# A change to a kernel

A Trainium2 kernel in Tile. Each change is traced through the code before it is run; then its result is given, and at the end why.

## The inputs

From the reference program:

~~~python
D_MODEL = 1024
BATCH = 1
SEQ = 512
DEPTH = 1
CTX_LEN = 256
GRID_W = 64
MIX_W = D_MODEL
A_W = MIX_W // 2
A_GROUPS = 4
A_GROUP_DIM = A_W // A_GROUPS
A_CHUNK = 128
ROWS_PER_CHUNK = A_CHUNK // GRID_W
B_W = MIX_W - A_W
B_HEADS = 4
B_HEAD_DIM = B_W // B_HEADS
CONV_K = 3
GDN_CHUNK = 64
N_EXPERTS = 16
EC_CAPACITY = 2
EXPERT_FF = 1024
N_MOD = 6
NORM_EPS = 1e-6
COL_QKV = 3 * B_W
N_STATE_COLS = COL_QKV + 4 * B_HEADS
COL_Z_END = N_STATE_COLS + B_W
IN_COLS = COL_Z_END + 2 * A_W
DEPTH_2 = 2
N_EVEN = (DEPTH_2 + 1) // 2
N_ODD = DEPTH_2 // 2
GROUP_WIDTH = D_MODEL // 2
RET_HEADS = 4
RET_HEAD_DIM = GROUP_WIDTH // RET_HEADS
RET_W = RET_HEADS * RET_HEAD_DIM
RET_THETA = 10000.0
DIFF_HEADS = 4
DIFF_HEAD_DIM = GROUP_WIDTH // (2 * DIFF_HEADS)
DIFF_V_DIM = 2 * DIFF_HEAD_DIM
DIFF_QK_W = 2 * DIFF_HEADS * DIFF_HEAD_DIM
DIFF_V_W = DIFF_HEADS * DIFF_V_DIM
ROPE_THETA = 500000.0
DIFF_ROT_DIM = DIFF_HEAD_DIM // 4
MLA_HEADS = 4
MLA_Q_RANK = 256
MLA_KV_RANK = 128
def setup_inputs(seed=0):
    out = dict(first_inputs(seed))
    for name, value in second_inputs(seed + 1).items():
        if name != "x":
            out[name + "_2"] = value
    return out
def setup_inputs(seed=0):
    import zlib
    import numpy as np
    out = dict(_drawn_inputs(seed))
    spreads = {}
    factors = {'ctx': 3.898,
     'c_ctx': 6.684,
     'norm1_g': 2.727,
     'norm2_g': 4.051,
     'gdn_norm_g': 5.444,
     'gm_norm_g': 5.178,
     'gm_bs': 3.136,
     'b_router': 8.0,
     'ev_lq1_2': 199.0,
     'ev_lk1_2': 6.641,
     'ev_lq2_2': 46.136,
     'ev_lk2_2': 36.112,
     'ev_subln_2': 8.0,
     'od_q_norm_2': 21.59,
     'od_w_uq_2': 4.67,
     'od_kv_norm_2': 23.032,
     'od_gla_w2_f_2': 4.531,
     'od_gla_w2_b_2': 4.426,
     'od_gla_norm_2': 127.049,
     'moe_b_grp_2': 8.0,
     'moe_b_exp_2': 8.0}
    for name, (base, spread) in spreads.items():
        noise = np.random.default_rng([zlib.crc32(name.encode()), seed]).standard_normal(out[name].shape)
        drawn = base * np.exp(spread * noise) if base else spread * noise
        out[name] = jnp.asarray(drawn.astype(out[name].dtype))
    for name, factor in factors.items():
        out[name] = (out[name] * factor).astype(out[name].dtype)
    return out
~~~

## The kernel

This version passes the check below. Parts that the changes do not touch are left out, as marked.

~~~python
import math
from contextlib import ExitStack
import numpy as np
import concourse.bass as bass
import concourse.tile as tile
from concourse import mybir
F32 = mybir.dt.float32
F32R = mybir.dt.float32r
I32 = mybir.dt.int32
AF = mybir.ActivationFunctionType
OP = mybir.AluOpType
AX = mybir.AxisListType
PSUM = bass.MemoryType.PSUM
T = 512
D = 1024
NT = T // 128
KD = D // 128
# ... lines 18 to 20 left out
GRP = 4
# ... lines 22 to 58 left out
def bc(ap, n, at=-1):
    nd = len(ap.shape)
    pos = nd if at == -1 else at
    idx = tuple([slice(None)] * pos + [None] + [slice(None)] * (nd - pos))
    v = ap[idx]
    shape = list(v.shape)
    shape[pos] = n
    return v.to_broadcast(shape)
class Kernel:
    def __init__(self, tc, I, out, dbg=None):
        self.tc, self.nc, self.I, self.out, self.dbg = tc, tc.nc, I, out, dbg or {}
        self.es = ExitStack()
        self.wslot = 0
        self.waiting, self.share = [], 2
        self.order = list(range(NSLOT))
    def timed(self):
        return self.tc.block(schedule_with_timeline_sim=True)
    def setup(self):
        tc, nc = self.tc, self.nc
        self.cp = self.es.enter_context(tc.tile_pool(name="consts", bufs=1))
# ... lines 79 to 87 left out
        self.mod2 = self.cp.tile([128, 2, KD], F32, name="mod2")
        self.mhalf = self.cp.tile([128, 32], F32, name="mhalf")
        nc.gpsimd.memset(self.mhalf, -0.5)
        self.cols, rows = {}, [("final", "final_norm_g", None)] + \
            [(n, n + "_2", l) for n, l in (("ln1_g", 0), ("ln1_b", 0), ("ln2_g", 0), ("ln2_b", 0), ("ln1_g", 1), ("ln1_b", 1))]
        self.ncol = self.cp.tile([128, len(rows) * KD], F32, name="ncol")
        with tc.tile_pool(name="set", bufs=1) as sp, tc.tile_pool(name="setps", bufs=1, space=PSUM) as ps:
# ... lines 95 to 112 left out
    def load_w(self, src, n):
        kt = src.shape[0] // 128
        per = SLOT // n
        out = []
        for k0 in range(0, kt, per):
            m = min(per, kt - k0)
            t = self.slot()[:, :m * n].rearrange("p (k n) -> p k n", k=m)
            self.nc.sync.dma_start(t, src[k0 * 128:(k0 + m) * 128].rearrange("(k p) n -> p k n", p=128))
            out += [t[:, i, :] for i in range(m)]
        return out
# ... lines 123 to 132 left out
        self.work = [[f[:, i * D:(i + 1) * D] for i in range(2)] for f in flat]
    def open_moe(self, rowscale=None):
# ... lines 135 to 143 left out
        self.gs = mp.tile([128, 4], F32, name="gs")
# ... lines 145 to 153 left out
        V = self.nc.vector
        for k in range(NT):
            V.tensor_tensor(self.S[g % 2][:, k].rearrange("p (e s) -> p e s", e=GRP), bc(self.c("slots"), GRP, 1),
                            bc(self.pos[:, k, g * GRP:(g + 1) * GRP], 64), OP.is_equal)
# ... lines 158 to 215 left out
        py = self.mps.tile([128, 512], F32, name="py", bufs=1)
# ... lines 217 to 247 left out
        V = self.nc.vector
# ... lines 249 to 252 left out
        V, A = nc.vector, nc.scalar
        V.tensor_tensor(self.Sx, bc(self.c("slots")[:, :32], NT, 1), bc(self.posx, 32), OP.is_equal)
# ... lines 255 to 299 left out
        py = self.mps.tile([128, 512], F32, name="pg", bufs=2)
# ... lines 301 to 313 left out
    def moe_loop(self, E, load, after, nb=None, rows=()):
# ... lines 315 to 318 left out
        tiles = [(tt, n) for tt in range(NT) for n in range(2)]
        def step(e, W, more=False, then=None):
            g, j, half = e // GRP, e % GRP, e % 2
# ... lines 322 to 363 left out
        for e in range(E):
            W = Ws[e % depth]
# ... lines 366 to 374 left out
            with tc.If(v > 0) as some:
# ... lines 376 to 381 left out
                with several.Else():
                    step(e, W, True, following)
            with some.Else():
                step(e, W, False, following)
        for tt, n in tiles:
# ... lines 387 to 406 left out
    def project_out(self, ps, tag, bufs, tt, lhs, W):
        for n in range(2):
            p = ps.tile([128, 512], F32, name=tag, bufs=bufs)
            for k in range(KD):
                self.nc.tensor.matmul(p, lhs(tt, k), W[k][:, n * 512:(n + 1) * 512], start=(k == 0), stop=(k == KD - 1))
            x = self.X[:, tt, n * 512:(n + 1) * 512]
            self.nc.vector.tensor_tensor(x, x, p, OP.add)
    def residual(self, rows, eng):
        g, b = self.affine
        for t, r in zip(rows, (g, b)):
            if r is not None:
                self.bcast_into(t, r)
                self.nc.scalar.activation(t, t, AF.Copy, scale=ALPHA)
        for tt in range(NT):
            x = self.X[:, tt]
            eng.tensor_tensor(x, x, rows[0], OP.mult)
            if b is not None:
# ... lines 424 to 430 left out
    def tokens2(self, l, ps, lhs, W):
        nc, tc, I = self.nc, self.tc, self.I
        self.open_tokens(512)
        mp = self.mp
        V, A = nc.vector, nc.scalar
        gcol, bcol = self.cols["ln1_g", l], self.cols["ln1_b", l]
# ... lines 437 to 444 left out
        wb = self.work[0][1][:, :KD * 36].rearrange("p (k n) -> p k n", k=KD)
# ... lines 446 to 453 left out
        for tt in range(NT):
            self.project_out(ps, "S", 4, tt, lhs, W)
            x = self.X[:, tt]
            self.layer_norm(x, x, mp)
            xt = self.work[1][tt % 2].rearrange("p (a b) -> p a b", a=KD)
            for hk in range(2):
                p = ps.tile([128, 512], F32, name="tr", bufs=2)
                for kk in range(4):
                    k = hk * 4 + kk
                    nc.tensor.transpose(p[:, kk * 128:(kk + 1) * 128], x[:, k * 128:(k + 1) * 128], self.c("ident"))
# ... lines 464 to 470 left out
    def router2(self, l):
        nc, tc, I = self.nc, self.tc, self.I
        self.open_moe()
        mp, mps = self.mp, self.mps
        E = 32
        V, A = nc.vector, nc.scalar
        lg = self.lg
        sm = lambda name, *s: mp.tile([128, NT] + list(s), F32, name=name)
        G = lg[:, :, 0:4]
# ... lines 480 to 497 left out
        V.tensor_scalar(M, rep, BIG, None, op0=OP.is_ge)
# ... lines 499 to 523 left out
        nbf = self.work[1][0][0:1, :E * 14].rearrange("p (e b) -> p e b", b=14)
        V.tensor_scalar(nbc, pc[0:1, 0:E], 1.0 / 32, -2.0, op0=OP.mult, op1=OP.add)
        V.tensor_tensor(nbf, bc(nbc, 14), bc(self.c("slots")[0:1, 0:14], E, 1), OP.is_gt)
# ... lines 527 to 529 left out
    def moe2(self, l):
        nc, I = self.nc, self.I
        def load(e):
            return (self.load_w(I["moe_w_gate_2"][l, e], 512), self.load_w(I["moe_w_up_2"][l, e], 512),
                    self.load_w(I["moe_w_down_2"][l, e], 1024))
        self.residual(self.work[1], nc.gpsimd)
        last = l == 1
        self.affine = (I["ln2_g_2"][l], I["ln2_b_2"][l])
        self.norm_cols = (self.cols["ln2_g", 0], self.cols["ln2_b", 0])
# ... lines 539 to 548 left out
    def late(self, pool, *names):
        out = []
        for n in names:
# ... lines 552 to 555 left out
            out.append(t)
# ... lines 557 to 559 left out
    def set_order(self, order):
        self.order, self.wslot = list(order), 0
# ... lines 562 to 567 left out
    def stream(self, pool, loads):
        self.loads, self.parts, self.split_pool = list(loads), [], pool
    def parts_ahead(self, count):
        while len(self.parts) < count and self.loads:
            load, n = self.loads[0]
            if not isinstance(load, list):
                load = load()
            w, rest = load[0], load[1:]
            self.loads[:1] = [(rest, n)] if rest else []
            self.parts.append(self.split_w(self.split_pool, w, n))
    def proj(self, banks, ah, al, token_major, ctx=None):
        nc = self.nc
        for k in range(KD):
            self.parts_ahead(3)
            wh, wl = self.parts.pop(0)
            for m in range(len(banks)):
                c = slice(m * 128, (m + 1) * 128)
# ... lines 585 to 593 left out
            self.fill(self.share)
    def fill(self, share):
        while share > 0 and self.waiting:
            n, f = self.waiting.pop(0)
            f()
            share -= n
    def mixer1(self):
        nc, tc, I = self.nc, self.tc, self.I
        V, A, G = nc.vector, nc.scalar, nc.gpsimd
        R = self.R
# ... lines 604 to 610 left out
        qT = R(8, 0, 2048).rearrange("p (h t) -> p h t", h=4)
# ... lines 612 to 617 left out
        self.m1 = m1 = {"uT": uT, "ybT": R(7, 0, 2048).rearrange("p (t h j) -> p t h j", t=4, h=4),
                        "gt1": R(5, 0, 1024), "gt2": R(5, 1024, 512)}
        self.set_order(range(8))
# ... lines 621 to 623 left out
        pp = e2.enter_context(tc.tile_pool(name="m1p", bufs=1))
        ps = e2.enter_context(tc.tile_pool(name="m1ps", bufs=1, space=PSUM))
# ... lines 626 to 636 left out
        lmod = lambda j: self.load_w(I["w_mod"][0, :, j * 512:(j + 1) * 512], 512)
        lkey = lambda r: self.load_w(I["w_in"][0, r * 512:r * 512 + 512, 512:1024], 512)
        wmod = {j: lmod(j) for j in (0, 2)}
# ... lines 640 to 648 left out
        turn = [0]
        def ptr(names=("tr",)):
            turn[0] += 1
            return ps.tile([128, 512], F32, name=names[turn[0] % len(names)], bufs=1)
# ... lines 653 to 656 left out
        cols = mp.tile([128, 100], F32, name="cols")
        A.activation(cols, p[:, :100], AF.Copy)
        scT = mp.tile([128, KD, 32], F32, name="scT")
        G.memset(scT, 0.0)
        for j in range(2):
            A.activation(scT[:, :, j], cols[:, 8 * j:8 * j + 8], AF.Silu)
        cw = cols[:, 40:76]
# ... lines 664 to 667 left out
        for i in (2, 3, 4, 5, 0, 1):
# ... lines 669 to 675 left out
            for hk in range(2):
                p = ptr(PJ)
                for kk in range(4):
                    k = hk * 4 + kk
                    nc.tensor.transpose(p[:, kk * 128:(kk + 1) * 128], xn[:, k * 128:(k + 1) * 128], ident)
# ... lines 681 to 686 left out
        def mod_cols(ps, pool, tag, j, W, out, bias):
            ms = self.mod_chunk(ps, pool, W, tag)
            p = ps.tile([128, 512], F32, **tag)
            for d in range(4):
                nc.tensor.matmul(p[:, 2 * d:2 * d + 2], ms[:, d * 128:(d + 1) * 128], self.c("sel2")[:, 0:2], start=(d == 0),
                                 stop=(d == 3), skip_group_check=True)
            n = out.shape[2]
            V.tensor_tensor(out, p[:, 0:8].rearrange("p (d j) -> p d j", j=2)[:, :, 0:n], bc(bias, n), OP.add)
        def inputs(i):
            for j in (i, 2 + i):
                mod_cols(ps, pp, {"name": "tr", "bufs": 1}, j, wmod[j], modc[:, 4 * j:4 * j + 4], cols[:, 24 + 4 * j:28 + 4 * j])
            sc = modc[:, 8 + 4 * i:12 + 4 * i]
            V.scalar_tensor_tensor(sc, sc, 1.0, bc(cols[:, 16 + 4 * i:20 + 4 * i], 2), op0=OP.add, op1=OP.mult)
# ... lines 700 to 705 left out
        wmod.update((j, lmod(j)) for j in (1, 3))
        Wk += lkey(1)
        self.set_order([2, 3, 0, 1])
        m6 = lambda n, *s: mp.tile([128, 6] + list(s), F32, name=n)
        Gc, neG, egl, ew, ct = m6("Gc", 8), m6("neG", 8), m6("egl", 8), m6("ew", 8), m6("ct", 8)
# ... lines 711 to 716 left out
        half = mp.tile([128, 32], F32, name="half")
        G.memset(half, 0.5)
# ... lines 719 to 735 left out
        win = lambda c0, n=512: self.load_w(I["w_in"][0, :, c0:c0 + n], n)
# ... lines 737 to 739 left out
        hd = lambda m: slice(m * 128, (m + 1) * 128)
        def after_ab():
# ... lines 742 to 760 left out
            V.tensor_tensor(ew, pG[:, 48:96].rearrange("p (t u) -> p t u", u=8), Gc, OP.subtract)
            A.activation(egl, pG[:, 48:96].rearrange("p (t u) -> p t u", u=8), AF.Exp)
            A.activation(ew, ew, AF.Exp)
# ... lines 764 to 767 left out
        def after_k():
            for m in range(4):
                norms(kTc[:, m], 256, lambda t: slice(t * 4 + m, t * 4 + m + 1))
                norms(kT[:, m], 512, lambda t: slice(8 + t * 4 + m, 9 + t * 4 + m))
            V.tensor_scalar(nkr, nmp[:, 0:24].rearrange("p (t h) -> p t h", h=4), 1e-6, None, op0=OP.add)
            V.reciprocal(rk2, nkr)
            G.tensor_tensor(nk.rearrange("p t h -> p (t h)"), nkr.rearrange("p t h -> p (t h)"), half[:, :24], OP.pow)
# ... lines 775 to 781 left out
        def after_q():
            for m in range(4):
                norms(qT[:, m], 512, lambda t: slice(24 + t * 4 + m, 25 + t * 4 + m))
# ... lines 785 to 812 left out
        def block_products(t):
            kt, tk = (kT, slice((t - 2) * 128, (t - 1) * 128)) if t >= 2 else (kTc, slice(t * 128, (t + 1) * 128))
            p = ptr().rearrange("p (h t) -> p h t", h=4)
            for h in range(4):
                nc.tensor.matmul(p[:, h], kt[:, h, tk], kt[:, h, tk], start=(h == 0), stop=True, skip_group_check=True)
            kk = pp.tile([128, 4, 128], F32, name="sqk", tag="vt", bufs=3)
            A.activation(kk, p, AF.Copy)
            kkd = mp.tile([128, 4, 32], F32, name="kkd", bufs=2)
            for q in range(4):
                r = slice(32 * q, 32 * q + 32)
                G.tensor_copy(kkd[r], kk[r, :, r])
            nc.sync.dma_start(mat(dK[16 * t:16 * t + 16]).rearrange("(h q) i j -> (q i) h j", q=4), kkd)
            nc.sync.dma_start(dP[128 * t:128 * t + 128], kk.rearrange("p h t -> p (h t)"))
        def substitution(b):
# ... lines 827 to 833 left out
            def start():
                for d in range(2):
                    dst = slice(d * o, d * o + o)
# ... lines 837 to 853 left out
            def part(out, x, y, i, c, j):
                w = tmp[:n, :i * c * j].rearrange("p (i c j) -> p i c j", i=i, c=c)
                V.tensor_tensor(w, bc(x, c, 2), bc(y, i, 1), OP.mult)
                V.tensor_reduce(out, w, AX.X, OP.add)
            turned = lambda ap: ap.rearrange("p c i -> p i c")
            lo, hi = slice(0, 8), slice(8, 16)
            def below(i, c):
                j = slice(c.start // 8 * 8, 16)
                part(turned(N3[:, c, 16 + i.start:16 + i.stop]), N3[:, 16 + i.start:16 + i.stop, j], X3[:, c, j],
                     i.stop - i.start, c.stop - c.start, j.stop - j.start)
            def corner(i, c):
                part(turned(X3[:, c, 16 + i.start:16 + i.stop]), turned(X3[:, 16:16 + i.stop, 16 + i.start:16 + i.stop]),
# ... lines 866 to 875 left out
            return [(0, start), (2, decay), (2, product)] + \
                [(0.4 + k * k / 240, lambda k=k: row(k)) for k in range(1, 16)] + \
                [(1.2, lambda i=i, c=c: below(i, slice(c, c + 4))) for c in (0, 4) for i in (lo, hi)] + \
                [(1.2, lambda c=c: below(slice(0, 16), slice(c, c + 4))) for c in (8, 12)] + \
                [(1.2, lambda a=a: corner(*a)) for i, n in ((lo, 2), (hi, 4)) for a in ((i, slice(16 * c // n, 16 * (c + 1) // n)) for c in range(n))] + \
                [(0.6, finish)]
        later = None
# ... lines 883 to 885 left out
        for what, c0 in blocks:
            if what == "ab":
# ... lines 888 to 893 left out
                later()
                later = None
# ... lines 896 to 899 left out
                first = substitution(0)
                for n, f in first[:3]:
                    f()
                self.waiting = [(1, lambda t=t: block_products(t)) for t in range(2, 6)] + \
                    [(1, lambda m=m: rows_k(m)) for m in range(4)] + first[3:]
# ... lines 905 to 907 left out
            if what == "k":
                self.waiting = [(6, lambda: None), (2, lambda: inputs(1))]
# ... lines 910 to 915 left out
            if what in "kqv":
                f0, dst, dstc = {"k": (4, kT, kTc), "v": (8, vT, vTc), "q": (0, qT, None)}[what]
                for m in range(4):
                    conv(B[m], 512, f0 + m, dst[:, m])
                    if dstc is not None and m % 2:
                        for i in (m - 1, m):
                            conv(pc[i], 256, f0 + i, dstc[:, i])
            if later:
                later()
            later = {"k": after_k, "v": after_v, "q": after_q}.get(what)
            if what == "v":
                self.waiting += substitution(1)
# ... lines 928 to 948 left out
            elif what == "u":
# ... lines 950 to 954 left out
                for gr in range(4):
                    A.activation(uT[:, gr], B[gr], AF.Gelu)
                    p = ptr(("tr", "pc0", "pc1"))
                    for t in range(NT):
                        c = slice(t * 128, (t + 1) * 128)
# ... lines 960 to 965 left out
            nc.sync.dma_start(self.dbg["uT"], uT)
        self.fill(1000)
        e2.close()
        e3 = ExitStack()
        gp = e3.enter_context(tc.tile_pool(name="gdn", bufs=1))
        e5 = ExitStack()
        gs = e5.enter_context(tc.tile_pool(name="gdnps", bufs=1, space=PSUM))
        O = self.X[:, :, 0:512].rearrange("p t (h d) -> p t h d", h=4)
        UF, T64 = [[], []], []
        for d in range(2):
            for j in range(3):
                UF[d].append(gp.tile([128, 4, 128], F32, name=f"uf{d}{j}"))
                G.memset(UF[d][j], 0.0)
            T64.append(gp.tile([128, 4, 64], F32, name=f"t64{d}"))
# ... lines 980 to 990 stand in the diff
        def build_T(t, d, j):
            lat = t >= 2
            tk = slice((t - 2) * 128, (t - 1) * 128) if lat else slice(t * 128, (t + 1) * 128)
            kt = kT if lat else kTc
            u0 = 4 * d
            gb, kk = gt("gb", 3), gt("kk", 3)
            fl = lambda x: x.rearrange("p h t -> p (h t)")
            r0 = 24 * d + 4 * t
            nc.sync.dma_start(fl(gb), dGr[r0:r0 + 4].rearrange("(o h) t -> o (h t)", o=1).to_broadcast([128, 512]))
            nc.sync.dma_start(fl(kk), dP[128 * t:128 * t + 128])
            ED = gt("ED")
            for h in range(4):
                V.scalar_tensor_tensor(ED[:, h], gb[:, h], Gc[:, t, u0 + h:u0 + h + 1], self.c("maskb" if d else "maskf"),
                                       op0=OP.subtract, op1=OP.min)
# ... lines 1005 to 1011 stand in the diff
            for h in range(4):
# ... lines 1013 to 1025 stand in the diff
            blocks = mat((dY if d else dX)[b][16 * u:16 * u + 16]).rearrange("(h q) i j -> q i h j", q=4)
# ... lines 1027 to 1032 stand in the diff
            nQ = sm("nQ")
            p = pJ()
            for a in (0, 64):
                for h in range(4):
                    nc.tensor.matmul(p[dst(a), h, :32], M3[src(a), h, dst(a)], Tc[src(a), h], start=(h == 0), stop=True,
# ... lines 1038 to 1044 stand in the diff
                    nc.tensor.matmul(p[dst(a), h, :32], Uf[dst(a), h, dst(a)], Pc[dst(a), h], start=(h == 0), stop=True,
                                     skip_group_check=True, tile_position=(dst(a).start, dst(a).start))
# ... lines 1047 to 1053 stand in the diff
                G.tensor_copy(T6[a + q:a + q + 32, :, q:q + 32], Tc[a + q:a + q + 32])
            G.tensor_copy(T6[dst(a), :, src(a).start - a:src(a).start - a + 32], nQ[dst(a)])
            o = 64 - a
            sA, sO = slice(a, a + 64), slice(o, o + 64)
            p = pJ()
            for h in range(4):
# ... lines 1060 to 1073 stand in the diff
            kt, ktk, vv = (kT, ktok, vn) if lat else (kTc, ktokc, vnc)
            hd = lambda h: slice(h * 128, (h + 1) * 128)
            u0 = 4 * d
            v4 = vv[:, ti].rearrange("p (h e) -> p h e", h=4)
            r = gt("r")
            if S[d] is not None:
                p = pS()
# ... lines 1081 to 1094 stand in the diff
                    nc.tensor.matmul(po[:, h], qg[:, h], S[d][:, h], start=(h == 0), stop=False, skip_group_check=True)
                for h in range(4):
                    nc.tensor.matmul(po[:, h], AT[:, h], vp[:, h], start=False, stop=True, skip_group_check=True)
                if ti in seen:
                    V.tensor_tensor(O[:, ti], O[:, ti], po, OP.add)
# ... lines 1100 to 1107 stand in the diff
            for h in range(4):
                if S[d] is None:
                    A.activation(Sn[:, h], p[:, h], AF.Copy)
                else:
                    V.scalar_tensor_tensor(Sn[:, h], S[d][:, h], egl[:, t, u0 + h:u0 + h + 1], p[:, h], op0=OP.mult, op1=OP.add)
# ... lines 1113 to 1119 stand in the diff
            V.tensor_tensor(st[:, 4:8], rq[:, t], rq[:, t], OP.mult)
            V.tensor_tensor(st[:, 0:4], st[:, 0:4], st[:, 4:8], OP.mult)
# ... lines 1122 to 1128 stand in the diff
            for h in range(4):
                nc.tensor.transpose(p[:, h], y[:, h], ident)
            A.activation(m1["ybT"][:, t], p, AF.Copy)
        gt2 = m1["gt2"]
        mtag = {"name": "pJ", "bufs": 3}
        def mod_row(j, W):
            ms = self.mod_chunk(gs, gp, W, mtag)
            br = gp.tile([128, 512], F32, name="br")
            nc.sync.dma_start(br, I["b_mod"][0:1, j * 512:(j + 1) * 512].to_broadcast([128, 512]))
            p = gs.tile([128, 512], F32, **mtag)
            nc.tensor.matmul(p, self.c("selb"), ms, start=True, stop=True)
            if j < 6:
                V.tensor_tensor(m1["gt1"][:, (j - 4) * 512:(j - 3) * 512], p, br, OP.add)
            else:
                r = slice(64 * (j - 10), 64 * (j - 10) + 64)
# ... lines 1144 to 1151 stand in the diff
                    P[t, n] = gs.tile([128, 512], F32, name="pA", bufs=2)
# ... lines 1153 to 1203 stand in the diff
        mp = self.mp
        E = 16
        wr = mp.tile([128, KD, E], F32, name="wr")
        nc.sync.dma_start(wr, I["w_router"][0].rearrange("(k p) n -> p k n", p=128))
        br = self.bcast_row(mp, "br", I["b_router"][0], E)
        self.gt2 = mp.tile([128, 512], F32, name="gt2")
        G.tensor_copy(self.gt2, m1["gt2"])
        self.mod = (self.mod2[:, 0], self.mod2[:, 1])
        pl = gs.tile([128, 512], F32, name="pJ", bufs=3)
        for i, t in enumerate(tiles):
# ... lines 1214 to 1223 stand in the diff
            for hk in range(2):
                q = gs.tile([128, 512], F32, name="pS", bufs=3)
                for kk in range(4):
                    k = hk * 4 + kk
                    nc.tensor.transpose(q[:, kk * 128:(kk + 1) * 128], f[:, k * 128:(k + 1) * 128], ident)
                for kk in range(4):
                    k = hk * 4 + kk
                    self.modulate(k, ft[:, k], q[:, kk * 128:(kk + 1) * 128])
            for k in range(KD):
                nc.tensor.matmul(pl[:, t * E:(t + 1) * E], ft[:, k], wr[:, k], start=(i == 0 and k == 0),
                                 stop=(k == KD - 1), skip_group_check=True)
            A.activation(self.xh[:, t], f, AF.Copy)
            V.tensor_tensor(self.xl[:, t], f, self.xh[:, t].bitcast(F32), OP.subtract)
        self.lg = mp.tile([128, NT, E], F32, name="lg")
        V.tensor_tensor(self.lg, pl[:, :NT * E].rearrange("p (t e) -> p t e", t=NT), bc(br, NT, 1), OP.add)
        e5.close()
        es.close()
        self.set_order([8, 9, 10, 11, 0, 1, 2, 3, 4, 5, 6, 7])
    def mod_chunk(self, ps, pool, W, tag):
        nc = self.nc
        p = ps.tile([128, 512], F32, **tag)
        for i in range(2):
            for q in range(4):
                nc.tensor.matmul(p[32 * q:32 * q + 32], self.scT[:, 2 * q + i], W[2 * q + i], start=(i == 0), stop=(i == 1),
# ... lines 1248 to 1251 left out
    def router1(self):
        nc = self.nc
        V, A = nc.vector, nc.scalar
# ... lines 1255 to 1257 left out
        E = 16
        sm = lambda name, *s: mp.tile([128, NT] + list(s), F32, name=name)
# ... lines 1260 to 1270 left out
        cur = self.work[0][0][:E, :T]
        A.activation(cur, pt[:E], AF.Copy)
        top = mp.tile([E, 8], F32, name="top")
        for r in range(8):
            V.max(top, cur)
            V.match_replace(cur, top, cur, -1.0)
        msk = self.work[0][1][:E].rearrange("p (a t) -> p a t", a=2)
        V.tensor_scalar(msk[:, 0], cur, 0.0, None, op0=OP.is_lt)
# ... lines 1279 to 1286 left out
    def moe1(self):
        I = self.I
        def load(e):
            return tuple(self.load_w(I[n][0, e], 1024) for n in ("w_gate", "w_up", "w_down"))
        def after(tt):
            st = self.mp.tile([128, 2], F32, name="rms", bufs=2)
            self.rms_norm(self.X[:, tt], self.X[:, tt], self.work[1][tt % 2], st)
        self.moe_loop(16, load, after)
        self.affine = (I["final_norm_g"], None)
        self.norm_cols = (self.cols["final", 0], None)
        self.moe_stack.close()
    def x_transposed(self, pool, ps, tag, bufs, xtag):
# ... lines 1299 to 1302 left out
        for k in range(KD):
# ... lines 1304 to 1307 left out
            if b is None:
# ... lines 1309 to 1316 left out
        V, h = self.nc.vector, rd // 2
# ... lines 1318 to 1321 left out
    def tile_transposes(self, ps, tag, bufs, src, dst, scale=1.0):
# ... lines 1323 to 1327 left out
    def mixer2(self):
        nc, tc, I = self.nc, self.tc, self.I
        V, A, G = nc.vector, nc.scalar, nc.gpsimd
        R = self.R
        fm = lambda s: R(s, 0, 2048).rearrange("p (h t) -> p h t", h=4)
        qT, kT, rv, rg, dqT, dkT, dv = (fm(s) for s in range(4, 11))
        retT, difT = fm(11), fm(4)
        self.set_order(range(4))
# ... lines 1336 to 1338 left out
        pp = e2.enter_context(tc.tile_pool(name="m2p", bufs=1))
        ps = e2.enter_context(tc.tile_pool(name="m2ps", bufs=1, space=PSUM))
        w_in = lambda j: self.load_w(I["ev_w_in_2"][0, :, j * 512:(j + 1) * 512], 512)
# ... lines 1342 to 1367 left out
        G.iota(dist, [[1, 896]], base=-384, channel_multiplier=-1, allow_small_or_imprecise_dtypes=True)
        G.tensor_scalar(dneg, dist, -1.0, 0.0, op0=OP.mult, op1=OP.max)
        G.tensor_scalar(dist, dist, 0.0, None, op0=OP.max)
# ... lines 1371 to 1378 left out
        def retention():
            for h in range(4):
                SP = pp.tile([128, NT, T], F32, name="SP", bufs=1)
                for a in range(NT):
                    p = ps.tile([128, 512], F32, name="at", bufs=2)
                    nc.tensor.matmul(p, kT[:, h, a * 128:(a + 1) * 128], qT[:, h], start=True, stop=True)
                    V.tensor_tensor(SP[:, a], p, tab[:, h, 384 - 128 * a:896 - 128 * a], OP.mult)
                p = ps.tile([128, 512], F32, name="at", bufs=2)
# ... lines 1387 to 1404 left out
        for j, what in enumerate(("rq", "rk", "rv", "rg", "dq", "dk", "dv")):
            B = [ps.tile([128, 512], F32, name=f"pj{m}", bufs=1) for m in range(4)]
            self.proj(B, ah, al, True)
            for t in range(NT):
                tk = slice(t * 128, (t + 1) * 128)
                if what in ("rq", "rk"):
# ... lines 1411 to 1413 left out
                    self.tile_transposes(ps, "tr", 2, x, (qT if what == "rq" else kT)[:, :, tk], 1.0 if what == "rq" else 128.0 ** -0.5)
                elif what in ("dq", "dk"):
# ... lines 1416 to 1420 left out
                    self.tile_transposes(ps, "tr", 2, x.rearrange("p (h j) d -> p h (j d)", j=2), (dqT if what == "dq" else dkT)[:, :, tk])
# ... lines 1422 to 1432 left out
        dp = e3.enter_context(tc.tile_pool(name="m2d", bufs=1))
        ds = e3.enter_context(tc.tile_pool(name="m2ds", bufs=1, space=PSUM))
        self.layout(ds, ("po", 1), ("S", 4), ("tr", 2))
        for t in range(NT):
            tk = slice(t * 128, (t + 1) * 128)
            po = ds.tile([128, 4, 128], F32, name="po", bufs=1)
            for h in range(4):
                mx = dp.tile([128, 8], F32, name="mx", bufs=4)
                E = []
                for j in range(2):
                    pr = slice(64 * j, 64 * j + 64)
                    p = ds.tile([128, 512], F32, name="S", bufs=4)
                    nc.tensor.matmul(p, dqT[pr, h, tk], dkT[pr, h], start=True, stop=True)
# ... lines 1446 to 1449 left out
                    E.append(e)
# ... lines 1451 to 1478 left out
            self.tile_transposes(ds, "tr", 2, o, difT[:, :, tk], sub)
        W = self.load_w(I["ev_w_out_2"][0], 1024)
        self.tokens2(0, ds, lambda tt, k: (retT if k < 4 else difT)[:, k % 4, tt * 128:(tt + 1) * 128], W)
        e3.close()
        es.close()
        self.set_order([5, 6, 7, 8, 9, 10, 0, 1, 2, 3, 11, 4])
    def mixer3(self):
        nc, tc, I = self.nc, self.tc, self.I
        V, A, G = nc.vector, nc.scalar, nc.gpsimd
        R = self.R
# ... lines 1489 to 1493 left out
        self.set_order(range(4))
# ... lines 1495 to 1499 left out
        pp = e2.enter_context(tc.tile_pool(name="m3p", bufs=1))
        ps = e2.enter_context(tc.tile_pool(name="m3ps", bufs=1, space=PSUM))
        win = lambda c0, n: self.load_w(w_in[:, c0:c0 + n], n)
# ... lines 1503 to 1527 left out
        gb = mp.tile([128, 4], F32, name="gb")
        A.activation(gb, p[:, 0:4], AF.Copy)
        B = pj()
        self.proj([x[:, :416] for x in B], ah, al, True)
        for t in range(NT):
            tk = slice(t * 128, (t + 1) * 128)
# ... lines 1534 to 1565 left out
            for x, dst in ((xq, qTm), (xk, kTm)):
# ... lines 1567 to 1569 left out
                A.activation(dst[0:96, :, tk], h4(p[0:96]), AF.Copy)
# ... lines 1571 to 1575 left out
        for d in range(2):
            la = R(5, 0, 1024).rearrange("p (b t) -> p b t", b=2)
            for b in range(2):
                p = ptr()
                nc.tensor.matmul(p, w2[96:128, d, b * 128:(b + 1) * 128], lr[96:128], start=True, stop=True, tile_position=(96, 0))
                bias = gb[:, 2 * d + b:2 * d + b + 1]
# ... lines 1582 to 1587 left out
                for c in range(NT):
                    s = slice(c * 128, (c + 1) * 128)
# ... lines 1590 to 1600 left out
        for dst in (gv, gg):
            B = pj()
            self.proj(B, ah, al, True)
            for t in range(NT):
                A.activation(dst[:, t], B[t], AF.Copy if dst is gv else AF.Silu)
                if dst is gg:
# ... lines 1607 to 1611 left out
        dp = e4.enter_context(tc.tile_pool(name="m3d", bufs=1))
# ... lines 1613 to 1617 left out
        AT = dp.tile([128, NT, 4, 128], F32, name="AT")
# ... lines 1619 to 1625 left out
        def score_pair(c, p):
            for q in range(2):
                r = slice(64 * q, 64 * q + 64)
                for i in range(2):
                    s = slice((c + i) * 128, (c + i + 1) * 128)
# ... lines 1631 to 1633 left out
        ATv = AT.rearrange("p c (b q) t -> p c b q t", q=2)
        def scores(c, tri, first):
            p = [ds.tile([128, 2, 2, 128], F32, name="S", bufs=4) for q in range(2)]
            score_pair(c, p)
            for q in range(2):
                dst, m = ATv[:, c:c + 2, :, q], bc(bc(tri, 2, 1), 2, 1)
                if first:
# ... lines 1641 to 1645 left out
        for d in range(2):
# ... lines 1647 to 1663 left out
            for j in range(3):
# ... lines 1665 to 1676 left out
                for q in range(2):
                    r = slice(64 * q, 64 * q + 64)
# ... lines 1679 to 1695 left out
        with tc.If(v > 0):
            V.memset(AT, 0.0)
            for d in range(2):
                tri = lstr if d else self.c("uinc")
                for i in range(8):
                    if i == 7 and d:
                        break
                    if i < 7:
# ... lines 1704 to 1707 left out
                        V.tensor_tensor(view(dd), cv, cv[:, :, at:at + 1].to_broadcast(list(cv.shape)), OP.subtract)
# ... lines 1709 to 1724 left out
        for c in range(NT):
            s = slice(c * 128, (c + 1) * 128)
            po = ds.tile([128, 4, 128], F32, name="po", bufs=1)
            for h in range(4):
                nc.tensor.matmul(po[:, h], AT[:, c, h], gv[:, c, h * 128:(h + 1) * 128], start=(h == 0), stop=False, skip_group_check=True)
# ... lines 1730 to 1737 left out
        for t in range(NT):
            tk = slice(t * 128, (t + 1) * 128)
            po = ds.tile([128, 4, 128], F32, name="po", bufs=1)
            zz = ap.tile([128, 4], F32, name="zz", bufs=2)
            for h in range(4):
                mx = ap.tile([128, 2], F32, name="mx", bufs=4)
                p = ds.tile([128, 512], F32, name="S", bufs=4)
                nc.tensor.matmul(p, qTm[0:96, h, tk], kTm[0:96, h], start=True, stop=True)
# ... lines 1746 to 1757 left out
            self.tile_transposes(ds, "tr", 2, o, mlaT[:, :, tk])
        W = self.load_w(I["od_w_out_2"][0], 1024)
        self.tokens2(1, ds, lambda tt, k: (mlaT if k < 4 else glaT)[:, k % 4, tt * 128:(tt + 1) * 128], W)
        e3.close()
        es.close()
        self.set_order([6, 7, 8, 9, 10, 11, 0, 1, 2, 3, 4, 5])
    def rms_heads(self, pool, po, mul, tag):
        V, A = self.nc.vector, self.nc.scalar
# ... lines 1766 to 1774 left out
def build(tc, I, out, dbg=None):
# ... lines 1776 to 1787 left out
def kernel(**inputs):
# ... lines 1789 to 1792 left out
    for name, a in list(inputs.items()) + [("consts", CONST_ARRAY)]:
# ... lines 1794 to 1801 left out
~~~

## The check

Each version is built for the chip and then run in the instruction-level simulator with its race detector on. The run must end, and the outputs must be finite and agree with the reference within bounds. A version can fail by a data race, a semaphore race, a deadlock, NaN or inf, wrong values, a read of memory that it has not written, or a refusal by the build. The simulator fills memory that was never written with NaN and refuses most reads of bytes that still belong to an earlier tile. Tile gives a tile its slot at its first write; tiles of one tag take their slots in the order in which the code first writes them, while other ready work may be reordered; a deadlock over slots is found when the kernel is built.

## Change 1, to the kernel above

~~~diff
--- before.py
+++ after.py
@@ -980,11 +980,10 @@
             G.memset(T64[d], 0.0)
         gt = lambda n, b=2: gp.tile([128, 4, 128], F32, name=n, bufs=b)
         sm = lambda n, w=32, b=2: gp.tile([128, 4, w], F32, name=n, bufs=b)
-        pA = lambda: gs.tile([128, 4, 128], F32, name="pA", bufs=2)
         pJ = lambda: gs.tile([128, 4, 128], F32, name="pJ", bufs=3)
         pS = lambda: gs.tile([128, 4, 128], F32, name="pS", bufs=3)
         S = [None, None]
-        seen, QK = set(), {}
+        seen, built = set(), {}
         def mm4(p, l, r, st=True, sp=True):
             for h in range(4):
                 nc.tensor.matmul(p[:, h], l(h), r(h), start=st and h == 0, stop=sp, skip_group_check=True)
@@ -1005,7 +1004,7 @@
             A.activation(ED, ED, AF.Exp)
             qg = None
             if lat:
-                qg = gt("qg")
+                qg = gt("qg", 4)
                 A.activation(qg, gb, AF.Exp)
                 G.tensor_tensor(qg, qg, qT[:, :, tk], OP.mult)
             M3 = gt("M3")
@@ -1013,13 +1012,10 @@
                 V.scalar_tensor_tensor(M3[:, h], kk[:, h], ct[:, t, u0 + h:u0 + h + 1], ED[:, h], op0=OP.mult, op1=OP.mult)
             AT = None
             if lat:
-                if t not in QK:
-                    p = pA()
-                    mm4(p, lambda h: kt[:, h, tk], lambda h: qT[:, h, tk])
-                    QK[t] = gt(f"qk{t}", 1)
-                    A.activation(QK[t], p, AF.Copy)
-                AT = gt("AT")
-                V.tensor_tensor(AT, QK[t], ED, OP.mult)
+                p = pS()
+                mm4(p, lambda h: kt[:, h, tk], lambda h: qT[:, h, tk])
+                AT = gt("AT", 4)
+                V.tensor_tensor(AT, p, ED, OP.mult)
             b, u = unit(t, d)
             Tc = Tall[1 + d][:, u % 4] if b else Tall[0][:, u]
             Uf = UF[d][j % 3]
@@ -1027,6 +1023,7 @@
             for q in range(4):
                 r = slice(32 * q, 32 * q + 32)
                 nc.sync.dma_start(Uf[r, :, r], blocks[q])
+            yield
             Pc = sm("Pc")
             src = lambda a: slice(a + 32, a + 64) if d else slice(a, a + 32)
             dst = lambda a: slice(a, a + 32) if d else slice(a + 32, a + 64)
@@ -1038,7 +1035,7 @@
                                      skip_group_check=True, tile_position=(src(a).start, dst(a).start))
             for a in (0, 64):
                 A.activation(Pc[dst(a)], p[dst(a), :, :32], AF.Copy)
-            self.fill(1)
+            yield
             p = pJ()
             for a in (0, 64):
                 for h in range(4):
@@ -1047,7 +1044,7 @@
             for a in (0, 64):
                 A.activation(nQ[dst(a)], p[dst(a), :, :32], AF.Copy, scale=-1.0)
                 V.transpose(Uf[src(a), :, dst(a)], nQ[dst(a)])
-            self.fill(1)
+            yield
             a = 64 if d else 0
             T6 = T64[d]
             for q in (0, 32):
@@ -1060,14 +1057,15 @@
                 nc.tensor.matmul(p[sO, h, :64], M3[sA, h, sO], T6[sA, h], start=(h == 0), stop=True, skip_group_check=True)
             P6 = sm("P6", 64)
             A.activation(P6[sO], p[sO, :, :64], AF.Copy)
-            self.fill(1)
+            yield
             p = pJ()
             for h in range(4):
                 nc.tensor.matmul(p[sA, h, :64], P6[sO, h], Uf[sO, h, sO], start=(h == 0), stop=True, skip_group_check=True)
             A.activation(Uf[sA, :, sO], p[sA, :, :64], AF.Copy, scale=-1.0)
-            self.fill(1)
-            return qg, AT, Uf
-        def scan(t, d, qg, AT, Uf):
+            yield
+            built[d, j] = qg, AT, Uf
+        def scan(t, d, j):
+            qg, AT, Uf = built.pop((d, j))
             lat = t >= 2
             tk = slice((t - 2) * 128, (t - 1) * 128) if lat else slice(t * 128, (t + 1) * 128)
             ti = t - 2 if lat else t
@@ -1081,14 +1079,16 @@
                 mm4(p, lambda h: kt[:, h, tk], lambda h: S[d][:, h])
                 for h in range(4):
                     V.scalar_tensor_tensor(r[:, h], p[:, h], neG[:, t, u0 + h:u0 + h + 1], v4[:, h], op0=OP.mult, op1=OP.add)
-                self.fill(1)
+                yield
             else:
                 r = v4
             p = pS()
             mm4(p, lambda h: Uf[:, h], lambda h: r[:, h])
             vp = gt("vp")
             V.tensor_tensor(vp, p, bc(ct[:, t, u0:u0 + 4], 128), OP.mult)
-            self.fill(1)
+            yield
+            wp = gt("wp")
+            G.tensor_tensor(wp, vp, bc(ew[:, t, u0:u0 + 4], 128), OP.mult)
             if lat:
                 po = pS()
                 for h in range(4):
@@ -1100,8 +1100,7 @@
                 else:
                     seen.add(ti)
                     A.activation(O[:, ti], po, AF.Copy)
-            wp = gt("wp")
-            G.tensor_tensor(wp, vp, bc(ew[:, t, u0:u0 + 4], 128), OP.mult)
+            yield
             p = pS()
             mm4(p, lambda h: ktk[:, ti, hd(h)], lambda h: wp[:, h])
             Sn = gp.tile([128, 4, 128], F32, name=f"S{d}", bufs=2)
@@ -1113,7 +1112,7 @@
             S[d] = Sn
         order = ((0, 1, 2, 3, 4, 5), (1, 0, 5, 4, 3, 2))
         def norm_out(t):
-            o2 = gt("r")
+            o2 = gt("gb", 3)
             st = gp.tile([128, 12], F32, name="ost", bufs=2)
             for h in range(4):
                 A.activation(o2[:, h], O[:, t, h], AF.Square, accum_out=st[:, h:h + 1])
@@ -1122,7 +1121,8 @@
             V.tensor_scalar(st[:, 0:4], st[:, 0:4], 1.0 / 128, 1e-6, op0=OP.mult, op1=OP.add)
             self.rsqrt(st[:, 8:12], st[:, 0:4], 4)
             V.tensor_tensor(st[:, 8:12], st[:, 8:12], rq[:, t], OP.mult)
-            y = gt("vp")
+            yield
+            y = gt("kk", 3)
             V.tensor_tensor(y, O[:, t], bc(st[:, 8:12], 128), OP.mult)
             G.tensor_tensor(y, y, zg[:, t].rearrange("p (h e) -> p h e", h=4), OP.mult)
             p = pS()
@@ -1144,8 +1144,7 @@
                 V.tensor_tensor(gt2[r], p[r], br[r], OP.add)
         dXp = dram_t("dXp", T)
         gt1 = m1["gt1"]
-        tiles = (2, 1, 3, 0)
-        P = {}
+        P, W = {}, []
         def part(t, n, ks):
             for k in ks:
                 if k % 4 == 0:
@@ -1153,51 +1152,66 @@
                 l = uT[:, k, t * 128:(t + 1) * 128] if k < 4 else m1["ybT"][:, t, k - 4]
                 nc.tensor.matmul(P[t, n], l, W[k][:, n * 512:(n + 1) * 512], start=(k % 4 == 0), stop=(k % 4 == 3))
             return P[t, n]
-        def first(t, n):
+        def staged(t, n, half):
             tk, c = slice(t * 128, (t + 1) * 128), slice(n * 512, (n + 1) * 512)
             xs = self.X[:, 2 + n, 512:1024]
-            nc.sync.dma_start(xs, I["x"][0, tk, c])
-            p = part(t, n, (3,))
+            nc.sync.dma_start(xs, dXp[tk, c] if half else I["x"][0, tk, c])
+            p = part(t, n, (4 * half + 3,))
             tmp = gp.tile([128, 512], F32, name="cv", bufs=2)
             V.tensor_tensor(tmp, p, gt1[:, c], OP.mult)
             V.tensor_tensor(xs, xs, tmp, OP.add)
             nc.sync.dma_start(dXp[tk, c], xs)
-        later = [f for t in tiles for n in range(2)
-                 for f in [(1, lambda k=k, t=t, n=n: part(t, n, (k,))) for k in range(3)] + [(1, lambda t=t, n=n: first(t, n))]]
-        chunks = {2: (6, 0), 3: (7, 1), 4: (4, 2), 5: (5, 3), 6: (10, 5), 7: (11, 6), 8: (8, 7), 9: (9, 8)}
-        loads = {s: j for j, s in chunks.values()}
+        def pieces(t, half):
+            return [f for n in range(2) for f in
+                    [(1, lambda k=k, n=n: part(t, n, (k,))) for k in range(4 * half, 4 * half + 3)] + [(1, lambda n=n: staged(t, n, half))]]
+        lmods = lambda j: Wm.update({j: lmod(j)})
+        def modulation(j, then):
+            if j in (4, 5, 10, 11):
+                mod_row(j, Wm[j])
+            else:
+                i = j - 6
+                mod_cols(gs, gp, mtag, j, Wm[j], self.mod2[:, 1 - i // 2, 4 * (i % 2):4 * (i % 2) + 4].rearrange("p (d o) -> p d o", o=1),
+                         cols[:, 76 + 4 * i:80 + 4 * i])
+            then()
+        def wout(h):
+            W.extend(self.load_w(I["w_out"][0, 512 * h:512 * h + 512], 1024))
+            self.set_order([3, 0])
+        tiles = (2, 1, 3, 0)
+        work = [[], [(6, 8), (7, 9)], [(8, None), (9, 4)], [(4, 5), (5, 10)], [(10, 11), (11, -1)], [], []]
         Wm = {}
-        wout = lambda h: self.load_w(I["w_out"][0, 512 * h:512 * h + 512], 1024)
-        pend = None
         self.set_order([1, 2, 3, 0])
-        for s in range(6):
+        lmods(6)
+        lmods(7)
+        for s in range(7):
+            todo = []
             for d in range(2):
-                n = 2 * s + d
-                cur = (order[d][s], d) + build_T(order[d][s], d, s)
-                if pend:
-                    scan(*pend)
-                    if n >= 9:
-                        norm_out((2, 1, 3)[n - 9])
-                pend = cur
-                if n in chunks:
-                    j = chunks[n][0]
-                    if j in (4, 5, 10, 11):
-                        mod_row(j, Wm[j])
-                    else:
-                        i = j - 6
-                        mod_cols(gs, gp, mtag, j, Wm[j], self.mod2[:, 1 - i // 2, 4 * (i % 2):4 * (i % 2) + 4].rearrange("p (d o) -> p d o", o=1),
-                                 cols[:, 76 + 4 * i:80 + 4 * i])
-                if n == 4:
-                    W = wout(0)
-                    self.set_order([3, 0])
-                if n == 5:
-                    self.waiting = later
-                if n in loads:
-                    Wm[loads[n]] = lmod(loads[n])
-        W += wout(1)
-        scan(*pend)
+                if s > 0:
+                    todo.append(scan(order[d][s - 1], d, s - 1))
+                if s < 6:
+                    todo.append(build_T(order[d][s], d, s))
+            if s == 6:
+                todo += [norm_out(2), norm_out(1)]
+            mods = [lambda j=j, n=n: modulation(j, (lambda: wout(0)) if n is None else (lambda: wout(1)) if n < 0 else (lambda: lmods(n)))
+                    for j, n in work[s]]
+            turn = 0
+            while todo:
+                for g in list(todo):
+                    if next(g, self) is self:
+                        todo.remove(g)
+                    self.fill(1)
+                turn += 1
+                if mods and turn % 2:
+                    mods.pop(0)()
+            for f in mods:
+                f()
+            if s == 3:
+                self.waiting = [f for t in tiles for f in pieces(t, 0)]
+            if s == 6:
+                self.waiting += pieces(2, 1) + pieces(1, 1)
         V.scalar_tensor_tensor(self.mod2[:, 0], self.mod2[:, 0], 1.0, cols[:, 92:100], op0=OP.add, op1=OP.mult)
-        norm_out(0)
+        for t in (3, 0):
+            for _ in norm_out(t):
+                pass
         self.fill(1000)
         e3.close()
         self.open_tokens(1024)
@@ -1214,10 +1228,11 @@
             x = self.X[:, t]
             nc.sync.dma_start(x, dXp[t * 128:(t + 1) * 128])
             f = self.work[0][i % 2]
-            for n in range(2):
-                c = slice(n * 512, (n + 1) * 512)
-                V.tensor_tensor(f[:, c], part(t, n, range(4, 8)), gt1[:, c], OP.mult)
-                V.tensor_tensor(x[:, c], x[:, c], f[:, c], OP.add)
+            if i > 1:
+                for n in range(2):
+                    c = slice(n * 512, (n + 1) * 512)
+                    V.tensor_tensor(f[:, c], part(t, n, range(4, 8)), gt1[:, c], OP.mult)
+                    V.tensor_tensor(x[:, c], x[:, c], f[:, c], OP.add)
             st = mp.tile([128, 2], F32, name="rms", bufs=2)
             self.rms_norm(x, f, f, st)
             ft = self.work[1][i % 2].rearrange("p (a b) -> p a b", a=KD)
~~~

### Trace

1. Hunks in order.
   - The `pA` lambda goes and `QK` becomes `built`.
   - `qg` goes to 4 buffers. The `qk{t}` tiles go, and `AT` (now 4 buffers) is formed straight from a `pS` bank.
   - `build_T` becomes a generator with five `yield`s and stores into `built[d, j]`.
   - `scan` becomes a generator taking `j`; `wp` moves ahead of the `po` block.
   - `norm_out` takes tags `gb` and `kk` and yields once.
   - `first` becomes `staged(t, n, half)`, with a second half for tokens 2 and 1.
   - Weight loads follow `work`, and a round-robin loop drives everything.
   - The final token loop skips `part` for `i <= 1`.

2. Space. Each gone `qk2..qk5` is 4*128*4 = 2048 bytes, 8192 in total. `qg` and `AT` each gain two tiles of 2048, 8192 in total, so the growth is zero. PSUM tags are `pA` 2, `pJ` 3 and `pS` 3, each 2 KiB wide: eight banks, as before.

3. `V.tensor_tensor(AT, p, ED, OP.mult)`: `p` is PSUM fp32, `ED` is SBUF. The Trainium skill's PSUM page allows VectorE one tensor input from PSUM, and there is exactly one here. `wp` runs on GpSimd over `vp`, `ew` and `wp`, all SBUF. Legal.

4. Can `qg` or `AT` run out of slots, now that they live from a build to the next step's scan? At s=2 the two builds write tiles 1 and 2 (t=2 forward, t=5 backward; j=0 and 1 are not `lat`). At s=3 the builds write tiles 3 and 4 while scans of j=2 still read 1 and 2. At s=4 tile 5 needs tile 1, whose last reader is the `po` matmul of `scan(2, 0, 2)` in step 3, already issued. At s=5 the pattern repeats, and s=6 only scans. Four buffers match four live tiles.

5. Do two-buffer tags survive the interleave? `M3`, `Pc`, `nQ` and `P6` have one live tile per direction, and both builds finish before the next step's `while todo` starts. `r`, `vp` and `wp` likewise have one per running scan. `ED`, `gb` and `kk` are consumed before the first `yield`. `o2` on `gb` and `y` on `kk` are short-lived. `ost` holds two tiles at s=6, for `norm_out(2)` and `norm_out(1)`, with 2 buffers; tokens 3 and 0 then run one after the other. No cycle appears.

6. PSUM across yields: every `pS()` and `pJ()` result is evacuated before the `yield` that follows it: `AT`, `Pc` copy, `nQ` copy plus transpose, `P6` copy, `Uf[sA, :, sO]` copy, `r`, `vp`, `O`, `Sn`, and the `ybT` copy in `norm_out`. A `mod_row` or `mod_cols` falling between turns therefore finds no bank held by a suspended generator. `pA` is used only by `part`, whose pieces leave the FIFO `self.waiting` in order, so one open `P[t, n]` exists at a time.

7. Is `Uf` overwritten before its scan? `UF[d][j % 3]`: the j=0 tile is read by the scan in step 1 and rewritten by DMA in step 3. j=2 is read in step 3 and rewritten in step 5. `T64[d]` is per direction. `S[d]` has two buffers, and only one scan per direction runs at a time. The chain through `S[d]` stays in order because scan j ends before scan j+1 is created.

8. Does the first trip break? At s=0 only builds run. At s=1 `scan(0, 0, 0)` pops `built[0, 0]`, stored by the sixth `next` of step 0; `S[d] is None`, so `r = v4` and one yield is skipped. `next(g, self) is self` removes a finished generator; a plain `yield` gives None. At s=6 `scan(5, 0, 5)` and `scan(2, 1, 5)` run with the two norms.

9. Are O[:, 2] and O[:, 1] complete for those norms? Index 2 is t=4: forward j=4, backward j=3. Index 1 is t=3: forward j=3, backward j=4. Both are scanned by s=5. Index 0 needs backward j=5 and index 3 forward j=5, both in s=6, and `for t in (3, 0)` comes after. At the first visits no two directions meet the same `ti` in one step: j=2 gives 0 and 3, j=3 gives 1 and 2. `seen` is right.

10. Weight slots. Order [1,2,3,0]: chunk 6 in 1, 7 in 2; at s=1, 8 in 3 after chunk 6 is used, and 9 in 0 after 7. At s=2, `wout(0)` goes to slot 1 (chunk 6 spent), then order [3,0] puts 4 in 3 (8 spent). At s=3, 5 goes to 0 (9 spent) and 10 to 3 (4 spent). At s=4, 11 goes to 0 (5 spent) and `wout(1)` to 3 (10 spent). This takes one slot per load, as the old schedule did. The inner lambdas capture the defaulted `n`, so each `then` has its own value; `None` is tested before `n < 0`.

11. Does `staged` read `gt1` before it exists? `mod_row` for 4 and 5 runs in s=3 and `self.waiting` is set at its end. `W[0..3]` came in s=2. Second-half pieces are queued after s=6, with `W[4..7]` from s=4 and `ybT` of tokens 2 and 1 written. `k % 4` starts at 4 and stops at 7.

12. Is the DRAM read-modify-write ordered? `staged` with half 1 reads `dXp[tk, c]`, adds, and writes it back. The half-0 write of the same token precedes it in FIFO order. The Trainium skill's DMA page says two DMAs are not ordered by their queue, so a dependency is needed. `dXp = dram_t("dXp", T)` has its body left out, but the old code already wrote `dXp` and read it back through the same object. The `xs` buffer adds a chain too: the write-back reads `xs`, which later loads of the same n overwrite, and eight pieces per token separate reuse. All four first halves precede any second half.

13. Final loop: tokens 2 and 1 load a full `dXp` row containing both halves; tokens 3 and 0 add `part(t, n, range(4, 8))`. Skipping the `f` writes leaves `rms_norm(x, f, f, st)`; the call in `moe1`, `rms_norm(X, X, work, st)`, places output second and scratch third, so `f` is not an input.

14. Names: `turn = 0` rebinds the list that `ptr` indexes. `ptr` users in `self.waiting` drain at `self.fill(1000)` before `e2.close()`, and the printed later code uses `pS`, `pJ` and `gs.tile`. `half` is a parameter in `staged` and `pieces`, so it does not disturb the tile of that name. `W` is one list filled by `extend`.

15. Weighing: no fault followed through. The riskiest new access is the second-half reload of `dXp`, held by the FIFO position of the half-0 `nc.sync.dma_start(dXp[tk, c], xs)` and the tracked DRAM tile. The four-deep `qg`/`AT` lifetime is next, closed by `gt("qg", 4)` and `gt("AT", 4)`. The forecast is a pass.

Verdict before the run: it passes the check (chance of passing: 85 in 100).

### Result

The version passed the check.

## Why change 1 passed

A near version deadlocked:

~~~text
DeadlockException: Deadlock detected!
Tile ost_3608 (needed by I-3613, InstTensorTensor from kernel.py::1120) is waiting for a slot of tag 'ost' (without tag= or offset=, a tile's tag is its name) of pool 'gdn' (bufs=2); all of that tag's slots are held by ost_3509, ost_3520.
Tile vp_3544 (needed by I-3545, InstTensorTensor from kernel.py::1127) is waiting for a slot of tag 'vp' (without tag= or offset=, a tile's tag is its name) of pool 'gdn' (bufs=2); all of that tag's slots are held by vp_3535, vp_3542.
If the tiles on a line above must be live at the same time, raise bufs= for their tag or give some of them another tag.
  line 1814, in kernel: with tile.TileContext(nc) as tc:
~~~

From that version to this one:

~~~diff
--- before.py
+++ after.py
@@ -981,5 +981,4 @@
         gt = lambda n, b=2: gp.tile([128, 4, 128], F32, name=n, bufs=b)
         sm = lambda n, w=32, b=2: gp.tile([128, 4, w], F32, name=n, bufs=b)
-        pA = lambda: gs.tile([128, 4, 128], F32, name="pA", bufs=2)
         pJ = lambda: gs.tile([128, 4, 128], F32, name="pJ", bufs=3)
         pS = lambda: gs.tile([128, 4, 128], F32, name="pS", bufs=3)
@@ -1014,5 +1013,5 @@
             AT = None
             if lat:
-                p = pA()
+                p = pS()
                 mm4(p, lambda h: kt[:, h, tk], lambda h: qT[:, h, tk])
                 AT = gt("AT", 4)
@@ -1114,5 +1113,5 @@
         order = ((0, 1, 2, 3, 4, 5), (1, 0, 5, 4, 3, 2))
         def norm_out(t):
-            o2 = gt("r")
+            o2 = gt("gb", 3)
             st = gp.tile([128, 12], F32, name="ost", bufs=2)
             for h in range(4):
@@ -1124,5 +1123,5 @@
             V.tensor_tensor(st[:, 8:12], st[:, 8:12], rq[:, t], OP.mult)
             yield
-            y = gt("vp")
+            y = gt("kk", 3)
             V.tensor_tensor(y, O[:, t], bc(st[:, 8:12], 128), OP.mult)
             G.tensor_tensor(y, y, zg[:, t].rearrange("p (h e) -> p h e", h=4), OP.mult)
~~~

The weakest place is the `s == 6` round, where two scans and two `norm_out` generators share the first two turns. In the passing version `y = gt("kk", 3)` takes a tag whose last users, the `build_T` calls, have finished, so `y` waits on no running scan.

The near version wrote `y = gt("vp")`. Turn 2 then creates vp_3535 and vp_3542 for the two scans and vp_3544 for `y`, and `vp` has two slots. The ids fit: one write, a `pS` tile and four matmuls fill 3536 to 3541, and I-3545 is the write of `y`.

Each scan's `vp` is freed only after turn 3, when the `po = pS()` matmuls read it. Tiles of one tag are first written in code order, and `norm_out`'s own `p = pS()` from turn 2 stands before that `po`. That `p` needs `y`, `y` needs a `vp` slot, and the slot needs `po`. This `pS` leg is likely; the message does not name it. `ost_3608`, a third norm, then waits behind the two unfinished ones.

The rule is the message's slot rule plus first-write order. In the earlier kernel `y = gt("vp")` was safe because `scan(*pend)` was issued whole before `norm_out`. The build stopped, so nothing reached a chip.

The trace in hindsight. The forecast was right. Step 5 came nearest: "`o2` on `gb` and `y` on `kk` are short-lived" names the deciding tags, but gives the weaker reason. What matters is that no `build_T` runs at `s == 6` and that `y` no longer waits on a scan's `vp` behind `pS` order; the cycle itself was not traced. One printed step is most likely false. Step 10 counts one slot per load, but `load_w` fits eight rows of 512 into one slot only if `SLOT` is at least 4096. The twelve slots that `set_order` lists would then take 192 KiB per partition, which with the 16 KiB of `self.X` is all of the roughly 208 KiB that the Trainium skill's SBUF page calls usable. At two slots per load, chunk 6 takes slots 1 and 2, chunk 7 takes 3 and 0, and each later load still follows the use of the chunk whose slots it takes, so the step's conclusion stands. Recounted: five `yield`s in `build_T`, 8192 bytes against 8192, 2 + 3 + 3 banks. Step 10 rests on the left-out slot code, step 12 on the left-out body of `dram_t`, step 13 on that of `rms_norm`, step 14 on the unprinted users of `ptr`; for the simulator the pass settles these doubts.

To carry over. When calls are turned into interleaved generators, recheck each tag shared between them: list the slots held at each yield, and whether the release needs a tile of another tag that stands later in code order than the waiter's own.
